# Last four-tile piece of the FFN down projection: Strassen-style products for the left half of the columns, resident split weights for the right half

A Trainium2 kernel in Tile, reviewed for correctness before it was run.

## The reference

~~~python
import math
import numpy as np
import jax
import jax.numpy as jnp
from jax import lax
D_MODEL = 2048
BATCH = 1
SEQ = 256
DEPTH = 1
GLA_HEADS = 4
GLA_KW = D_MODEL // 2
GLA_VW = D_MODEL
GLA_DK = GLA_KW // GLA_HEADS
GLA_DV = GLA_VW // GLA_HEADS
GATE_RANK = 16
GATE_NORM = 16.0
CHUNK = 64
CONV_W = D_MODEL
CONV_K = 3
FFN_HIDDEN = 4 * D_MODEL
EPS = 1e-6
kernel_name = "hybrid_gla_shortconv_gated_merge"
_WIDTHS = (GLA_KW, GLA_KW, GLA_VW, GLA_VW, GATE_RANK, CONV_W, CONV_W, CONV_W, D_MODEL, D_MODEL)
IN_COLS = GLA_KW * 2 + GLA_VW * 2 + GATE_RANK + CONV_W * 3 + D_MODEL * 2
def rms_norm(x, g):
    xf = x.astype(jnp.float32)
    y = xf * lax.rsqrt(jnp.mean(xf * xf, axis=-1, keepdims=True) + EPS)
    return (y * g.astype(jnp.float32)).astype(x.dtype)
def _to_chunks(t):
    b, s, h, d = t.shape
    return jnp.transpose(t.reshape(b, s // CHUNK, CHUNK, h, d), (1, 0, 3, 2, 4))
def gla_chunked(q, k, v, log_a):
    b, s, h, dv = v.shape
    dk = q.shape[-1]
    qc = _to_chunks(q.astype(jnp.float32) * (dk ** -0.5))
    kc = _to_chunks(k.astype(jnp.float32))
    vc = _to_chunks(v.astype(jnp.float32))
    gc = _to_chunks(log_a.astype(jnp.float32))
    causal = jnp.tril(jnp.ones((CHUNK, CHUNK), dtype=bool))
    def step(state, inp):
        q_c, k_c, v_c, g_c = inp
        cum = jnp.cumsum(g_c, axis=2)
        last = cum[:, :, -1:, :]
        inter = jnp.einsum('bhtd,bhde->bhte', q_c * jnp.exp(cum), state)
        diff = cum[:, :, :, None, :] - cum[:, :, None, :, :]
        decay = jnp.exp(jnp.where(causal[None, None, :, :, None], diff, -jnp.inf))
        scores = jnp.einsum('bhtd,bhsd,bhtsd->bhts', q_c, k_c, decay)
        intra = jnp.einsum('bhts,bhse->bhte', scores, v_c)
        new_state = state * jnp.exp(last[:, :, 0, :, None]) + jnp.einsum(
            'bhcd,bhce->bhde', k_c * jnp.exp(last - cum), v_c)
        return new_state, inter + intra
    state0 = jnp.zeros((b, h, dk, dv), jnp.float32)
    _, out = lax.scan(step, state0, (qc, kc, vc, gc))
    return jnp.transpose(out, (1, 0, 3, 2, 4)).reshape(b, s, h, dv)
def causal_depthwise_conv(u, w):
    c = u.shape[-1]
    return lax.conv_general_dilated(
        u, w.reshape(CONV_K, 1, c).astype(u.dtype), window_strides=(1,),
        padding=((CONV_K - 1, 0),), dimension_numbers=('NWC', 'WIO', 'NWC'),
        feature_group_count=c)
def setup_inputs(seed: int = 0) -> dict:
    key = jax.random.key(seed)
    ks = jax.random.split(key, 20)
    n = jax.random.normal
    f = jnp.float32
    return {
        "x": n(ks[0], (BATCH, SEQ, D_MODEL), f),
        "g_mix": 1.0 + 0.02 * n(ks[1], (DEPTH, D_MODEL), f),
        "w_in": n(ks[2], (DEPTH, D_MODEL, IN_COLS), f) * D_MODEL ** -0.5,
        "w_gate_up": n(ks[3], (DEPTH, GATE_RANK, GLA_KW), f) * GATE_RANK ** -0.5,
        "b_gate": 0.02 * n(ks[4], (DEPTH, GLA_KW), f),
        "g_gla_norm": 1.0 + 0.02 * n(ks[5], (DEPTH, GLA_DV), f),
        "w_gla_out": n(ks[6], (DEPTH, GLA_VW, D_MODEL), f) * GLA_VW ** -0.5,
        "conv_w": n(ks[7], (DEPTH, CONV_K, CONV_W), f) * CONV_K ** -0.5,
        "w_conv_out": n(ks[8], (DEPTH, CONV_W, D_MODEL), f) * CONV_W ** -0.5,
        "w_o": n(ks[9], (DEPTH, D_MODEL, D_MODEL), f) * D_MODEL ** -0.5,
        "g_ffn": 1.0 + 0.02 * n(ks[10], (DEPTH, D_MODEL), f),
        "w_ffn_up": n(ks[11], (DEPTH, D_MODEL, FFN_HIDDEN), f) * D_MODEL ** -0.5,
        "w_ffn_down": n(ks[12], (DEPTH, FFN_HIDDEN, D_MODEL), f) * FFN_HIDDEN ** -0.5,
        "g_final": 1.0 + 0.02 * n(ks[13], (D_MODEL,), f),
    }
def reference(x, g_mix, w_in, w_gate_up, b_gate, g_gla_norm, w_gla_out, conv_w,
              w_conv_out, w_o, g_ffn, w_ffn_up, w_ffn_down, g_final):
    b, s, _ = x.shape
    splits = np.cumsum(_WIDTHS)[:-1].tolist()
    for l in range(DEPTH):
        h = rms_norm(x, g_mix[l])
        proj = jnp.einsum('bsd,dn->bsn', h, w_in[l])
        (q, k, v, r, lr, cb, cc, cx, ga, gb) = jnp.split(proj, splits, axis=-1)
        gate_pre = jnp.einsum('bsr,rk->bsk', lr, w_gate_up[l]) + b_gate[l]
        log_a = jax.nn.log_sigmoid(gate_pre.astype(jnp.float32)) / GATE_NORM
        o = gla_chunked(q.reshape(b, s, GLA_HEADS, GLA_DK),
                        k.reshape(b, s, GLA_HEADS, GLA_DK),
                        v.reshape(b, s, GLA_HEADS, GLA_DV),
                        log_a.reshape(b, s, GLA_HEADS, GLA_DK))
        o = rms_norm(o, g_gla_norm[l]).reshape(b, s, GLA_VW).astype(x.dtype)
        y_a = jnp.einsum('bse,ed->bsd', o * jax.nn.silu(r), w_gla_out[l])
        u = causal_depthwise_conv(cc * cx, conv_w[l])
        y_b = jnp.einsum('bsc,cd->bsd', cb * u, w_conv_out[l])
        merged = jax.nn.sigmoid(ga) * y_a + jax.nn.sigmoid(gb) * y_b
        x = x + jnp.einsum('bsd,de->bse', merged, w_o[l])
        h2 = rms_norm(x, g_ffn[l])
        hid = jnp.square(jax.nn.relu(jnp.einsum('bsd,df->bsf', h2, w_ffn_up[l])))
        x = x + jnp.einsum('bsf,fd->bsd', hid, w_ffn_down[l])
    return rms_norm(x, g_final)
_drawn_inputs = setup_inputs
def setup_inputs(seed=0):
    import zlib
    import numpy as np
    out = dict(_drawn_inputs(seed))
    spreads = {}
    factors = {'b_gate': 8.0, 'g_gla_norm': 8.0, 'g_ffn': 3.448, 'g_final': 2.781}
    for name, (base, spread) in spreads.items():
        noise = np.random.default_rng([zlib.crc32(name.encode()), seed]).standard_normal(out[name].shape)
        drawn = base * np.exp(spread * noise) if base else spread * noise
        out[name] = jnp.asarray(drawn.astype(out[name].dtype))
    for name, factor in factors.items():
        out[name] = (out[name] * factor).astype(out[name].dtype)
    return out
~~~

## The kernel before

This version passed the check below.

Parts that the change does not touch are left out, as marked.

~~~python
from contextlib import ExitStack
import concourse.bass as bass
import concourse.tile as tile
from concourse import mybir
from concourse._compat import with_exitstack
F32 = mybir.dt.float32
F32R = mybir.dt.float32r
U8 = mybir.dt.uint8
AF = mybir.ActivationFunctionType
ALU = mybir.AluOpType
PSUM = bass.MemoryType.PSUM
P = 128
T = 256
D = 2048
KT = D // P
EPS = 1e-6
HEADS = 4
GATE_NORM = 16.0
LEVELS = (4, 8, 16, 32, 64)
NM = len(LEVELS) * 64 + 128 + 3 * 64
PIECES = (12, 12, 12, 12, 12, 4)
@with_exitstack
def block_kernel(ctx, tc, xT, wq, wk, wlr, wv, wr, wcb, wcc, wcx, wga, wgb, wgu,
                 wgla, wconv, wo, wup, wdown, cols, gfin, consts, masks, out):
    nc = tc.nc
    cpool = ctx.enter_context(tc.tile_pool(name="cpool", bufs=1))
    apool = ctx.enter_context(tc.tile_pool(name="apool", bufs=1))
    bpool = ctx.enter_context(tc.tile_pool(name="bpool", bufs=1))
    wst = ctx.enter_context(tc.tile_pool(name="wst", bufs=4))
    wsp = ctx.enter_context(tc.tile_pool(name="wsp", bufs=5))
    p1 = ExitStack()
    tp = p1.enter_context(tc.tile_pool(name="tp", bufs=2))
    scp = p1.enter_context(tc.tile_pool(name="scp", bufs=1))
    psx = ExitStack()
    mmp = psx.enter_context(tc.tile_pool(name="mmp", bufs=4, space=PSUM))
    auxp = psx.enter_context(tc.tile_pool(name="auxp", bufs=3, space=PSUM))
    stp = psx.enter_context(tc.tile_pool(name="stp", bufs=1, space=PSUM))
    def wsplit(src):
        st = wst.tile([P, 2048], F32, tag="wst", name="wst_t")
        nc.sync.dma_start(out=st, in_=src)
        halves = []
        for hf in range(2):
            s = st[:, hf * 1024:(hf + 1) * 1024]
            hi = wsp.tile([P, 1024], F32R, tag="whi", name="whi")
            lo = wsp.tile([P, 1024], F32R, tag="wlo", name="wlo")
# ... lines 46 to 61 left out
    def ws_product(src, act, before_tail=None):
        halves = wsplit(src)
        ps = mmp.tile([P, 512], F32, tag="mm", name="ps_mm")
# ... lines 65 to 72 left out
    def total(mc, out_t):
        main, corr = mc
        c = tp.tile([P, T], F32, tag="corr", name="corr")
# ... lines 76 to 78 left out
    def tmp(tag, bufs=2, w=T):
        return tp.tile([P, w], F32, tag=tag, name=tag, bufs=bufs)
# ... lines 81 to 83 left out
    def rsqrt_mean(ms, shape, tag, tag_t, bufs=2, pool=None):
        y = (pool or tp).tile(shape, F32, tag=tag, name=tag, bufs=bufs)
        t = (pool or tp).tile(shape, F32, tag=tag_t, name=tag_t, bufs=bufs)
# ... lines 87 to 92 left out
    SLOTS = {"hraw": 3, "x": 2, "st": 1, "ev": 2}
    a2 = [apool.tile([P, 2, 512], F32R, tag=tag, name="A2", bufs=n) for tag, n in SLOTS.items() for _ in range(n)]
    A = [a2[i // 2][:, i % 2, :] for i in range(KT)]
    B = [bpool.tile([P, 512], F32R, tag=f"B{i}", name=f"B{i}") for i in range(KT)]
    colt = cpool.tile([P, 84], F32, name="colt")
# ... lines 98 to 102 left out
    warm = cpool.tile([P, 2], F32, name="warm")
    nc.vector.memset(warm, 1.0)
    nc.scalar.copy(out=warm[:, 1:2], in_=warm[:, 0:1])
    rstd = scp.tile([P, T], F32, name="rstd")
    rcol = cpool.tile([P, 2], F32, name="rcol")
    cst = cpool.tile([P, 256], F32, name="cst")
    ident, ones = cst[:, 0:128], cst[:, 128:256]
    mask = scp.tile([P, NM], U8, name="mask")
    sc = [scp.tile([P, 3, P], F32, tag=f"sc{h}", name=f"sc{h}") for h in range(HEADS)]
    p2 = ExitStack()
    glp = p2.enter_context(tc.tile_pool(name="glp", bufs=1))
    qt = glp.tile([P, 8, T], F32, name="qt")
    kt_ = glp.tile([P, 8, T], F32, name="kt_")
    cum = glp.tile([P, 8, T], F32, name="cum")
    clast = glp.tile([P, 8], F32, name="clast")
    lrT = glp.tile([65, T], F32, name="lrT")
    def qk_evac(mc, dst, scale):
        s = total(mc, tmp("t0"))
        if scale is None:
            nc.vector.tensor_mul(out=dst, in0=s, in1=rstd)
        else:
            nc.vector.scalar_tensor_tensor(out=dst, in0=s, scalar=scale, in1=rstd, op0=ALU.mult, op1=ALU.mult)
    NF = 3
    with tc.tile_pool(name="xpool", bufs=1) as xpool:
        wl_st = xpool.tile([P, KT, 48], F32, name="wl_st")
        wl = xpool.tile([P, KT, 48], F32R, name="wl")
        fst = [wst.tile([P, 2048], F32, tag="wst", name="wst_t") for _ in range(NF)]
        fps = [mmp.tile([P, 512], F32, tag="mm", name="ps_mm") for _ in range(NF)]
        fsp = {}
        xts = []
        for g in range(4):
            xt = xpool.tile([P, 4, T], F32, tag=f"xt{g}", name=f"xt{g}")
            xts.append(xt)
            nx = 2 if g == 0 else 4
            nc.sync.dma_start(out=xt[:, :nx, :], in_=xT[g][:, :nx, :])
            for j in range(NF):
                nc.sync.dma_start(out=fst[j][:, g * 512:(g + 1) * 512], in_=wq[j][:, g * 512:(g + 1) * 512])
                if j == 0 and nx < 4:
                    nc.sync.dma_start(out=xt[:, nx:, :], in_=xT[g][:, nx:, :])
            for i in range(4):
                kt = g * 4 + i
                gc = g_mix[:, kt:kt + 1]
                nc.scalar.activation(A[kt][:, :T], xt[:, i, :], AF.Copy, scale=gc)
                nc.vector.scalar_tensor_tensor(out=A[kt][:, T:], in0=xt[:, i, :], scalar=gc,
                                               in1=A[kt][:, :T].bitcast(F32), op0=ALU.mult, op1=ALU.subtract)
            for j in range(NF):
                if g % 2 == 0:
                    fsp[j] = (wsp.tile([P, 1024], F32R, tag="whi", name="whi"),
                              wsp.tile([P, 1024], F32R, tag="wlo", name="wlo"))
                hi, lo = fsp[j]
                q4 = slice((g % 2) * 512, (g % 2 + 1) * 512)
                ws = fst[j][:, g * 512:(g + 1) * 512]
                nc.scalar.copy(out=hi[:, q4], in_=ws)
                nc.vector.tensor_sub(out=lo[:, q4], in0=ws, in1=hi[:, q4].bitcast(F32))
                ws_group(fps[j], fsp[j], A, g * 4, g * 4 + 4)
        nc.sync.dma_start(out=wl_st, in_=wlr)
        nc.sync.dma_start(out=cst, in_=consts)
        nc.scalar.copy(out=wl, in_=wl_st)
        nc.vector.tensor_sub(out=wl[:, :, 32:48], in0=wl_st[:, :, 0:16], in1=wl[:, :, 0:16].bitcast(F32))
        ps = mmp.tile([48, 512], F32, tag="mm", name="ps_lr")
        for kt in range(KT):
            nc.tensor.matmul(ps, lhsT=wl[:, kt, :], rhs=A[kt], start=(kt == 0), stop=(kt == KT - 1))
        st = stp.tile([P, T], F32, tag="st", name="st_x")
        acc = cum[:, 0:2, :]
        for g in range(8):
            xv = xts[g // 2][:, (g % 2) * 2:(g % 2) * 2 + 2, :]
            if g == 0:
                nc.scalar.activation(acc, xv, AF.Square)
            else:
                sq = cum[:, 2 + g % 3 * 2:4 + g % 3 * 2, :]
                nc.scalar.activation(sq, xv, AF.Square)
                nc.vector.tensor_add(out=acc, in0=acc, in1=sq)
        nc.vector.tensor_add(out=acc[:, 0, :], in0=acc[:, 0, :], in1=acc[:, 1, :])
        nc.tensor.matmul(st, lhsT=ones, rhs=acc[:, 0, :], start=True, stop=True)
        ms = tmp("ms", 1)
        nc.vector.tensor_scalar(out=ms, in0=st, scalar1=1.0 / D, scalar2=EPS, op0=ALU.mult, op1=ALU.add)
        r1 = rsqrt_mean(ms, [P, T], "t2", "t1")
        nc.vector.tensor_copy(out=rstd, in_=r1)
        for j in range(NF):
            qk_evac((fps[j][:, :T], fps[j][:, T:]), qt[:, j, :], 1.0 / 16.0)
        lc = tmp("t1")[:48, :]
        nc.scalar.copy(out=lc, in_=ps[:, T:])
        nc.vector.memset(lrT, 1.0)
        nc.vector.tensor_add(out=lc, in0=ps[:, :T], in1=lc)
        nc.vector.tensor_mul(out=lrT[:48, :], in0=lc, in1=rstd[:48, :])
    with tc.tile_pool(name="p2a", bufs=1) as p2a:
        wgu_t = p2a.tile([65, 1024], F32, name="wgu_t")
        nc.scalar.dma_start(out=wgu_t, in_=wgu)
        maskf = p2a.tile([P, NM], F32, name="maskf")
        nc.scalar.dma_start(out=maskf, in_=masks)
        def gate(jj):
            pgs, abs_ = [], []
            for j in (2 * jj, 2 * jj + 1):
                pg = auxp.tile([P, 2, T], F32, tag="aux", name="pg")
                for i in range(2):
                    d = 2 * j + i
                    nc.tensor.matmul(pg[:, i, :], lhsT=wgu_t[:, d * P:(d + 1) * P], rhs=lrT, start=True, stop=True)
                pg = pg.rearrange("p i t -> p (i t)")
                ab = p2a.tile([P, 512], F32, tag="ab", name="ab", bufs=2)
                nc.scalar.activation(ab, pg, AF.Abs)
                nc.scalar.activation(ab, ab, AF.Exp, scale=-1.0)
                pgs.append(pg)
                abs_.append(ab)
            for i in range(2):
                j = 2 * jj + i
# ... lines 208 to 225 left out
        for m in range(2):
            pt = auxp.tile([P, P], F32, tag="aux", name="pt_r")
            nc.tensor.transpose(pt, rstd[:, m * P:(m + 1) * P], ident)
            nc.vector.tensor_copy(out=rcol[:, m:m + 1], in_=pt[:, 0:1])
    gtp = p2.enter_context(tc.tile_pool(name="gtp", bufs=2))
    def score_level(hd, li):
# ... lines 232 to 235 left out
        e = gtp.tile([P, n, 2 * h], F32, tag="e", name="e")
# ... lines 237 to 239 left out
        ef = e.rearrange("p n w -> p (n w)")
        nc.scalar.activation(ef, ef, AF.Exp, scale=1.0 / GATE_NORM)
        ktl = gtp.tile([P, 2, T], F32, tag="ktl", name="ktl")
        nc.vector.tensor_mul(out=ktl.rearrange("p j t -> p (j t)"), in0=ef,
                             in1=kt_[:, 2 * hd:2 * hd + 2, :].rearrange("p j t -> p (j t)"))
        qtl = gtp.tile([P, 2, P], F32, tag="qtl", name="qtl")
# ... lines 246 to 249 left out
    def score_level_mm(hd, li, ktl, qtl):
        h = LEVELS[li]
        sp = auxp.tile([P, 2, 64], F32, tag="aux", name="sp")
        rows = 64 if h == 64 else P
        for m in range(2):
            for dt in range(2):
# ... lines 256 to 264 left out
    def score_rest(hd):
# ... lines 266 to 270 left out
        pr = gtp.tile([P, 2, 640], F32, tag="pr", name="pr", bufs=1)
# ... lines 272 to 274 left out
        e1 = gtp.tile([P, T], F32, tag="e1", name="e1", bufs=1)
        e2 = gtp.tile([P, P, 2], F32, tag="e2", name="e2", bufs=1)
        k0 = gtp.tile([P, P], F32, tag="k0", name="k0", bufs=1)
        t1 = gtp.tile([P, T], F32, tag="qtl", name="t1")
        nc.vector.tensor_sub(out=e1, in0=c2[:, :, 1], in1=c2[:, :, 0])
        nc.vector.tensor_sub(out=e2, in0=c4[:, :, 2:4], in1=c4[:, :, 1:2].broadcast_to([P, P, 2]))
        nc.scalar.activation(e1, e1, AF.Exp, scale=1.0 / GATE_NORM)
        nc.scalar.activation(e2, e2, AF.Exp, scale=1.0 / GATE_NORM)
        nc.vector.tensor_mul(out=t1, in0=e1, in1=q2[:, :, 1])
        nc.vector.tensor_mul(out=pr[:, :, 256:384], in0=t1.rearrange("p (j n) -> p j n", j=2),
# ... lines 285 to 287 left out
        for i in range(2):
            kk = k0 if i == 0 else k4[:, :, 1]
            nc.vector.tensor_mul(out=pr[:, :, 384 + i * P:512 + i * P].rearrange("p j (n w) -> p j n w", w=2),
                                 in0=e2.rearrange("p (j n) w -> p j n w", j=2),
                                 in1=kk.rearrange("p (j n) -> p j n", j=2).unsqueeze(3).broadcast_to([P, 2, 64, 2]))
        nc.vector.tensor_add(out=pr[:, 0, :], in0=pr[:, 0, :], in1=pr[:, 1, :])
        e = gtp.tile([P, 2, 2, P], F32, tag="e", name="ex")
        for dt in range(2):
            j = 2 * hd + dt
            nc.scalar.activation(e[:, 0, dt, :], cum[:, j, :P], AF.Exp, scale=-1.0 / GATE_NORM,
                                 bias=clast[:, j:j + 1])
        nc.scalar.activation(e[:, 1, :, :], cum[:, 2 * hd:2 * hd + 2, P:], AF.Exp, scale=1.0 / GATE_NORM)
        nc.vector.tensor_mul(out=e[:, 0, :, :], in0=e[:, 0, :, :], in1=kt_[:, 2 * hd:2 * hd + 2, :P])
        nc.vector.tensor_mul(out=e[:, 1, :, :], in0=e[:, 1, :, :], in1=qt[:, 2 * hd:2 * hd + 2, P:])
        return pr, e
    def score_rest_mm(hd, pr, e):
        sp = auxp.tile([P, 512], F32, tag="aux", name="spd")
        nc.tensor.matmul(sp, lhsT=ones, rhs=pr[:, 0, 0:512], start=True, stop=True)
        sp2 = auxp.tile([P, P], F32, tag="aux", name="spd2")
        nc.tensor.matmul(sp2, lhsT=ones, rhs=pr[:, 0, 512:640], start=True, stop=True)
        mo = len(LEVELS) * 64
        for m in range(2):
# ... lines 310 to 318 left out
        sx = auxp.tile([P, P], F32, tag="aux", name="spx")
# ... lines 320 to 323 left out
    for hd in range(HEADS):
        units.append((hd, None))
        units += [(hd, li) for li in range(len(LEVELS))]
    ready = []
    def next_unit():
        if ready:
            hd, li, ops = ready.pop(0)
            if li is None:
                score_rest_mm(hd, *ops)
            else:
                score_level_mm(hd, li, *ops)
        if units:
            hd, li = units.pop(0)
            ready.append((hd, li, score_rest(hd) if li is None else score_level(hd, li)))
    pz = [scp.tile([P, T + 2], F32, name=f"pz{i}") for i in range(2)]
    for p_ in pz:
        nc.vector.memset(p_[:, :2], 0.0)
    for i in range(KT):
# ... lines 342 to 350 left out
        w3 = cw[:, i * 3:i * 3 + 3]
        nc.scalar.activation(u, p_[:, 0:T], AF.Copy, scale=w3[:, 0:1])
        nc.vector.scalar_tensor_tensor(out=u, in0=p_[:, 1:T + 1], scalar=w3[:, 1:2], in1=u, op0=ALU.mult, op1=ALU.add)
        nc.vector.scalar_tensor_tensor(out=u, in0=p_[:, 2:T + 2], scalar=w3[:, 2:3], in1=u, op0=ALU.mult, op1=ALU.add)
# ... lines 355 to 362 left out
    vp = p3.enter_context(tc.tile_pool(name="vp", bufs=1))
    v = vp.tile([P, 2, D], F32, tag="v", name="v")
    def xs_matmuls(pss, act, kt, hi, lo, n):
        for m in range(2):
            ah = act[kt][:, m * P:(m + 1) * P]
            al = act[kt][:, T + m * P:T + (m + 1) * P]
            nc.tensor.matmul(pss[m], lhsT=ah, rhs=hi, start=(kt == 0), stop=False)
            nc.tensor.matmul(pss[m], lhsT=ah, rhs=lo, start=False, stop=False)
            nc.tensor.matmul(pss[m], lhsT=al, rhs=hi, start=False, stop=(kt == n - 1))
    def xs_product(srcs, act):
        pss = [mmp.tile([P, 512], F32, tag="mm", name="ps_xs") for _ in range(2)]
        for kg, src in enumerate(srcs):
            halves = wsplit(src)
            for kk in range(4):
                hi, lo = halves[kk // 2]
                sl = slice((kk % 2) * 512, (kk % 2 + 1) * 512)
                xs_matmuls(pss, act, kg * 4 + kk, hi[:, sl], lo[:, sl], len(srcs) * 4)
        return pss
    def xb_product(w, c, act):
        pss = [mmp.tile([P, 512], F32, tag="mm", name="ps_xb") for _ in range(2)]
        views = [ps.rearrange("p (b n) -> p b n", b=4) for ps in pss]
        for kg in range(4):
            st = wst.tile([P, 4, 512], F32, tag="wst", name="wst_t")
            nc.sync.dma_start(out=st, in_=w[4 * c:4 * c + 4, :, kg * 512:(kg + 1) * 512].rearrange("b p f -> p b f"))
            for hf in range(2):
                sh = st[:, :, hf * 256:(hf + 1) * 256]
                hi = wsp.tile([P, 4, 256], F32R, tag="whi", name="whi")
                lo = wsp.tile([P, 4, 256], F32R, tag="wlo", name="wlo")
                nc.scalar.copy(out=hi, in_=sh)
                nc.vector.tensor_sub(out=lo, in0=sh, in1=hi.bitcast(F32))
                for k2 in range(2):
                    sl = slice(k2 * P, (k2 + 1) * P)
                    xs_matmuls(views, act, kg * 4 + hf * 2 + k2, hi[:, :, sl], lo[:, :, sl], KT)
        return pss
    for c in range(4):
# ... lines 398 to 401 left out
    tb = vp.tile([P, 2, D], F32, name="tb")
    def gate_chunk(w, c, dst):
        pss = xb_product(w, c, A)
        for m in range(2):
            nc.scalar.activation(dst[m], pss[m], AF.Sigmoid, scale=rcol[:, m:m + 1])
    def gla_out(hd, dvs, os):
        if os is None:
            os = (vp.tile([P, 4, T], F32, tag="o", name="o", bufs=2),
                  vp.tile([P, T], F32, tag="ss", name="ss", bufs=2))
        o, ssum = os
        for dv in dvs:
            po = auxp.tile([P, T], F32, tag="aux", name="po")
            vs = slice(hd * 512 + dv * P, hd * 512 + (dv + 1) * P)
            nc.tensor.matmul(po, lhsT=v[:, 0, vs], rhs=sc[hd][:, 0:2, :].rearrange("p b t -> p (b t)"),
                             start=True, stop=False)
            nc.tensor.matmul(po[:, P:], lhsT=v[:, 1, vs], rhs=sc[hd][:, 2, :], start=False, stop=True)
            nc.vector.tensor_copy(out=o[:, dv, :], in_=po)
            if dv == 0:
                nc.scalar.activation(ssum, po, AF.Square)
            else:
                sq2 = tmp("t1")
                nc.scalar.activation(sq2, po, AF.Square)
                nc.vector.tensor_add(out=ssum, in0=ssum, in1=sq2)
        return os
    def gla_norm(o, ssum):
        st = stp.tile([P, T], F32, tag="st", name="st_o")
        nc.tensor.matmul(st, lhsT=ones, rhs=ssum, start=True, stop=True)
        ms = tmp("ms", 1)
        nc.vector.tensor_scalar(out=ms, in0=st, scalar1=1.0 / 512, scalar2=EPS, op0=ALU.mult, op1=ALU.add)
        ro = rsqrt_mean(ms, [P, T], "t2", "t1")
        for dv in range(4):
# ... lines 433 to 435 left out
    for c in range(4):
        cs = slice(c * 512, (c + 1) * 512)
        sg = [vp.tile([P, 512], F32, tag="half", name="sgb", bufs=3) for _ in range(2)]
# ... lines 439 to 445 left out
    for hd in range(HEADS):
        for dv in range(4):
# ... lines 448 to 456 left out
            if hd < HEADS - 1 and dv < 2:
                nxt = gla_out(hd + 1, [2 * dv, 2 * dv + 1], nxt if dv else None)
            if hd < HEADS - 1 and dv == 2:
                gla_norm(*nxt)
        if hd < HEADS - 1:
            o, ssum = nxt
    sga = vp.tile([P, 2, D], F32, tag="v", name="sga")
    for c in range(4):
        gate_chunk(wga, c, [sga[:, m, c * 512:(c + 1) * 512] for m in range(2)])
    def turn(c, mg):
        for b in range(4):
            pt = auxp.tile([P, 2, P], F32, tag="aux", name="pt_m")
# ... lines 469 to 472 left out
    for c in range(4):
# ... lines 474 to 477 left out
        mg = [vp.tile([P, 512], F32, tag="half", name="mg", bufs=3) for _ in range(2)]
        for m in range(2):
            nc.vector.tensor_mul(out=mg[m], in0=pss[m], in1=sga[:, m, cs])
            nc.vector.tensor_add(out=mg[m], in0=mg[m], in1=tb[:, m, cs])
        waiting.append((c, mg))
    first = ws_product(wo[0], A, lambda: turn(*waiting.pop()))
    p3.close()
    p1.close()
    tp = ctx.enter_context(tc.tile_pool(name="tp2", bufs=2))
    mp = ctx.enter_context(tc.tile_pool(name="mp", bufs=1))
    xtok = mp.tile([P, 2, D], F32, name="xtok")
    def to_tokens(i, xn):
        pt = auxp.tile([P, 2, P], F32, tag="aux", name="pt_x")
        for m in range(2):
            nc.tensor.transpose(pt[:, m, :], xn[:, m * P:(m + 1) * P], ident)
        nc.scalar.copy(out=xtok[:, :, i * P:(i + 1) * P], in_=pt)
    for i in range(KT):
        xr = tp.tile([P, 512], F32, tag="both", name="xr", bufs=2)[:, :T]
        nc.scalar.dma_start(out=xr, in_=xT[i // 4, :, i % 4, :])
        main, corr = ws_product(wo[i], A) if i else first
        xn = tmp("t0")
        nc.vector.tensor_add(out=xr, in0=corr, in1=xr)
        nc.vector.tensor_add(out=xn, in0=main, in1=xr)
        gc = g_ffn[:, i:i + 1]
        nc.scalar.activation(B[i][:, :T], xn, AF.Copy, scale=gc)
        nc.vector.scalar_tensor_tensor(out=B[i][:, T:], in0=xn, scalar=gc, in1=B[i][:, :T].bitcast(F32),
                                       op0=ALU.mult, op1=ALU.subtract)
        if i < KT - 1:
            to_tokens(i, xn)
    def to_rstd2(m, hf):
        junk = apool.tile([P, 1024], F32, tag="ev", name="junk", bufs=2)
        nc.scalar.activation(junk, xtok[:, m, hf * 1024:(hf + 1) * 1024], AF.Square,
                             accum_out=sq4[:, 2 * m + hf:2 * m + hf + 1])
    sq4 = cpool.tile([P, 4], F32, name="sq4")
    sq1 = cpool.tile([P, 2], F32, name="sq1")
    ms2 = cpool.tile([P, 2], F32, name="ms2")
    rs2 = cpool.tile([P, 2], F32, name="rs2")
    ssq = cpool.tile([P, 2, 5], F32, name="ssq")
    sqf = cpool.tile([P, 2], F32, name="sqf")
    msf = cpool.tile([P, 2], F32, name="msf")
    def up_product(src, ps, dst):
        halves = wsplit(src)
        for hf in range(2):
            ws_group(ps, halves[hf], B, 8 * hf, 8 * hf + 8)
        both = tp.tile([P, 512], F32, tag="both", name="both", bufs=2)
        nc.scalar.copy(out=both, in_=ps)
        h = tmp("t0")
        nc.vector.tensor_add(out=h, in0=both[:, :T], in1=both[:, T:])
        nc.scalar.activation(h, h, AF.Relu)
        nc.scalar.activation(dst, h, AF.Square)
    def hidden_tile():
        return apool.tile([P, 2, 2, 2, P], F32, tag="hraw", name="hraw", bufs=3)
# ... lines 530 to 532 left out
    up_product(wup[0], mmp.tile([P, 512], F32, tag="mm", name="ps_mm"), hcol(hid0, 0))
    to_tokens(KT - 1, xn)
    psx.close()
    ps7 = ctx.enter_context(tc.tile_pool(name="ps7", bufs=1, space=PSUM))
    FREE = ("f", "q1", "q6", "q7")
    def bank(tag):
        return ps7.tile([P, 512], F32, tag=tag, name="ps_" + tag)
    def residual_scale():
        nc.vector.tensor_add(out=sq1, in0=sq4[:, 0::2], in1=sq4[:, 1::2])
        nc.vector.tensor_scalar(out=ms2, in0=sq1, scalar1=1.0 / D, scalar2=EPS, op0=ALU.mult, op1=ALU.add)
        nc.vector.reciprocal(out=rs2, in_=ms2)
        for m in range(2):
            nc.vector.tensor_scalar(out=xtok[:, m, :], in0=xtok[:, m, :], scalar1=ms2[:, m:m + 1], scalar2=None,
                                    op0=ALU.mult)
    def operands(hr, sums):
        ah = mp.tile([P, 4, T], F32R, tag="ah", name="ah", bufs=3)
        al = mp.tile([P, 4, T], F32R, tag="al", name="al", bufs=3)
        hv = hr.rearrange("p a b m t -> p (a b) (m t)")
        nc.scalar.copy(out=ah, in_=hv)
        nc.vector.tensor_sub(out=al, in0=hv, in1=ah.bitcast(F32))
        if not sums:
            return ah, al, None, None
        a11, a21, a12, a22 = hr[:, :, 0, 0, :], hr[:, :, 0, 1, :], hr[:, :, 1, 0, :], hr[:, :, 1, 1, :]
        st = apool.tile([P, 2, 4, P], F32, tag="st", name="st_s", bufs=1)
        nc.vector.tensor_sub(out=st[:, :, 0, :], in0=a21, in1=a22)
        nc.vector.tensor_sub(out=st[:, :, 2, :], in0=a11, in1=a21)
        nc.vector.tensor_sub(out=st[:, :, 1, :], in0=st[:, :, 0, :], in1=a11)
        nc.vector.tensor_add(out=st[:, :, 3, :], in0=a12, in1=st[:, :, 1, :])
        sh = mp.tile([P, 2, 4, P], F32R, tag="sh", name="sh", bufs=3)
        sl = mp.tile([P, 2, 4, P], F32R, tag="sl", name="sl", bufs=3)
        nc.scalar.copy(out=sh, in_=st)
        nc.vector.tensor_sub(out=sl, in0=st, in1=sh.bitcast(F32))
        return ah, al, sh, sl
    A11, A12, A22 = (0, 0), (1, 0), (1, 1)
    S5, S2, S3, S4 = range(4)
    def left(ops, kp, which):
        ah, al, sh, sl = ops
        if isinstance(which, tuple):
            i, m = which
            return tuple(a[:, 2 * kp + i, m * P:(m + 1) * P] for a in (ah, al))
        return sh[:, kp, which, :], sl[:, kp, which, :]
    def down_src(kt, n):
        return wdown[(kt // KT * 4 + n) * 4 + kt % KT // 4]
    def s_tiles(kt, g, ops, qs, first, last):
        raw = []
        for n in (2 * g, 2 * g + 1):
            st = wst.tile([P, 2, 2, 512], F32, tag="wst", name="wst_t")
            nc.sync.dma_start(out=st.rearrange("p a b n -> p (a b n)"), in_=down_src(kt, n))
            raw.append(st)
        b11, b21, b12, b22 = (r[:, :, i, :] for r in raw for i in range(2))
        q1, q2, q3, q4, q5, q6, q7 = qs
        def step(src, which, ps):
            hi = wsp.tile([P, 2, 512], F32R, tag="whi", name="whi")
            lo = wsp.tile([P, 2, 512], F32R, tag="wlo", name="wlo")
            nc.scalar.copy(out=hi, in_=src)
            nc.vector.tensor_sub(out=lo, in0=src, in1=hi.bitcast(F32))
            for kp in range(2):
                lh, ll = left(ops, kp, which)
                nc.tensor.matmul(ps, lhsT=lh, rhs=hi[:, kp, :], start=first and kp == 0, stop=False)
                nc.tensor.matmul(ps, lhsT=lh, rhs=lo[:, kp, :], start=False, stop=False)
                nc.tensor.matmul(ps, lhsT=ll, rhs=hi[:, kp, :], start=False, stop=last and kp == 1)
        step(b11, A11, q1)
        yield
        step(b21, A12, q2)
# ... lines 597 to 599 left out
        x1, x2 = (apool.tile([P, 2, 512], F32, tag="x", name="x", bufs=2) for _ in range(2))
# ... lines 601 to 603 left out
        nc.vector.tensor_add(out=b12, in0=b12, in1=b22)
        step(b12, S3, q7)
        yield
        nc.vector.tensor_add(out=x2, in0=x1, in1=b22)
        step(x2, S2, q6)
        yield
        nc.vector.tensor_add(out=b21, in0=x2, in1=b21)
        step(b21, A22, q4)
        yield
    def s_banks():
        q23 = ps7.tile([P, 1024], F32, tag="q23", name="ps_q23")
        q45 = ps7.tile([P, 1024], F32, tag="q45", name="ps_q45")
        return q23, q45, (bank("q1"), q23[:, :512], q23[:, 512:], q45[:, :512], q45[:, 512:], bank("q6"), bank("q7"))
    def s_evac(banks, g):
        q23, q45, (q1, _, _, _, q5, q6, q7) = banks
        z1, z2 = (xtok[:, m, g * 1024:(g + 1) * 1024] for m in range(2))
        c = apool.tile([P, 1024], F32, tag="ev", name="c15", bufs=2)
        u = apool.tile([P, 1024], F32, tag="ev", name="u23", bufs=2)
        u2, u3 = u[:, :512], u[:, 512:]
        nc.scalar.copy(out=c[:, :512], in_=q1)
        nc.scalar.copy(out=c[:, 512:], in_=q5)
        nc.vector.tensor_add(out=z1, in0=q23, in1=z1)
        nc.vector.tensor_add(out=u2, in0=q6, in1=c[:, :512])
        nc.vector.tensor_add(out=u3, in0=q7, in1=u2)
        nc.vector.tensor_add(out=z2, in0=q45, in1=z2)
        nc.vector.tensor_sub(out=c[:, 512:], in0=c[:, 512:], in1=u2)
        nc.vector.tensor_add(out=z1, in0=z1, in1=c)
        nc.vector.tensor_add(out=z2[:, :512], in0=z2[:, :512], in1=u3)
        nc.vector.tensor_sub(out=z2[:, 512:], in0=z2[:, 512:], in1=u3)
    def plain_mm(ps, m, ops, i, hi, lo, start, stop):
        ah, al = (a[:, i, m * P:(m + 1) * P] for a in ops[:2])
        nc.tensor.matmul(ps, lhsT=ah, rhs=hi, start=start, stop=False)
        nc.tensor.matmul(ps, lhsT=ah, rhs=lo, start=False, stop=False)
        nc.tensor.matmul(ps, lhsT=al, rhs=hi, start=False, stop=stop)
    def plain_down(base, pops, g, after):
        pss = {(n, m): bank(FREE[2 * n + m]) for n in range(2) for m in range(2)}
        for j, ops in enumerate(pops):
            for n in range(2):
                halves = wsplit(down_src(base + 4 * j, 2 * g + n))
                for i in range(4):
                    hi, lo = halves[i // 2]
                    cs = slice((i % 2) * 512, (i % 2 + 1) * 512)
                    for m in range(2):
                        plain_mm(pss[n, m], m, ops, i, hi[:, cs], lo[:, cs], j == 0 and i == 0,
                                 j == len(pops) - 1 and i == 3)
            after(j)
        for (n, m), ps in pss.items():
            xs = xtok[:, m, g * 1024 + n * 512:g * 1024 + (n + 1) * 512]
            nc.vector.tensor_add(out=xs, in0=ps, in1=xs)
    def up_piece(p, between=None):
        hid = []
        for j in range(PIECES[p]):
            if p == j == 0:
                hid.append(hid0)
                continue
            if j % 4 == 0:
                hid.append(hidden_tile())
            if between:
                between(j)
            up_product(wup[sum(PIECES[:p]) + j], bank("f" if between else FREE[j % 4]), hcol(hid[j // 4], j % 4))
            if p == 0 and 2 <= j < 6:
                to_rstd2((j - 2) // 2, j % 2)
            if p == 0 and j == 6:
                residual_scale()
        return hid
    LAST = len(PIECES) - 1
    last = sum(PIECES[:LAST])
    wres = {}
    def keep(n):
        if n < 2:
            st = wst.tile([P, 2048], F32, tag="wst", name="wst_t")
            nc.sync.dma_start(out=st, in_=down_src(last, n))
            for i in range(4):
                hi, lo = B[8 * n + 2 * i], B[8 * n + 2 * i + 1]
                ws = st[:, i * 512:(i + 1) * 512]
                nc.scalar.copy(out=hi, in_=ws)
                nc.vector.tensor_sub(out=lo, in0=ws, in1=hi.bitcast(F32))
                wres[n, i] = hi, lo
        else:
            for hf, (hi, lo) in enumerate(wsplit(down_src(last, n))):
                for i in range(2):
                    wres[n, 2 * hf + i] = hi[:, i * 512:(i + 1) * 512], lo[:, i * 512:(i + 1) * 512]
    ops = [operands(h, True) for h in up_piece(0)]
    for p in range(LAST):
        base = sum(PIECES[:p])
        banks = s_banks()
        nd = len(ops)
        steps = [s_tiles(base + 4 * d, 0, ops[d], banks[2], d == 0, d == nd - 1) for d in range(nd)]
        todo = [st for st in steps for _ in range(7)]
        ups = PIECES[p + 1]
        done = [0]
        def run(upto):
            while done[0] < upto:
                next(todo[done[0]])
                done[0] += 1
        hid = up_piece(p + 1, lambda j: run(len(todo) * j // ups))
        run(len(todo))
        s_evac(banks, 0)
        nops = []
        def after(j):
            if j < len(hid):
                nops.append(operands(hid[j], p + 1 < LAST))
            if p == LAST - 1 and j < 2:
                keep(j)
        plain_down(base, ops, 1, after)
        ops = nops
    gf = [apool.tile([P, 2, 512], F32, tag="x", name="gf", bufs=2) for _ in range(2)]
    for i in range(2):
        nc.scalar.dma_start(out=gf[i].rearrange("p c n -> p (c n)"), in_=gfin[:, i * 1024:(i + 1) * 1024])
    def down_evac(ps, m, c0, w, k):
        xs = xtok[:, m, c0:c0 + w]
        nc.vector.tensor_add(out=xs, in0=ps, in1=xs)
        jk = apool.tile([P, 512], F32, tag="ev", name="jk", bufs=2)
        nc.scalar.activation(jk[:, :w], xs, AF.Square, scale=rs2[:, m:m + 1], accum_out=ssq[:, m, k:k + 1])
        if k < 3:
            nc.vector.tensor_mul(out=xs, in0=xs, in1=gf[c0 // 1024][:, c0 // 512 % 2, :w])
    def final_norm(m):
        nc.vector.tensor_reduce(out=sqf[:, m:m + 1], in_=ssq[:, m, :4 + m], op=ALU.add, axis=mybir.AxisListType.X)
        nc.vector.tensor_scalar(out=msf[:, m:m + 1], in0=sqf[:, m:m + 1], scalar1=1.0 / D, scalar2=EPS,
                                op0=ALU.mult, op1=ALU.add)
        rf = rsqrt_mean(msf[:, m:m + 1], [P, 1], "rf", "rf_t", 2, cpool)
        nc.vector.tensor_mul(out=rf, in0=rf, in1=rs2[:, m:m + 1])
        for c in (3, 0, 2, 1):
            xs = xtok[:, m, c * 512:(c + 1) * 512]
            if c == 3:
                nc.vector.scalar_tensor_tensor(out=xs, in0=xs, scalar=rf, in1=gf[1][:, 1, :],
                                               op0=ALU.mult, op1=ALU.mult)
            elif c == 2:
                nc.vector.tensor_scalar(out=xs, in0=xs, scalar1=rf, scalar2=None, op0=ALU.mult)
            else:
                nc.scalar.activation(xs, xs, AF.Copy, scale=rf)
            eng = nc.sync if c >= 2 else nc.scalar
            eng.dma_start(out=out[m * P:(m + 1) * P, c * 512:(c + 1) * 512], in_=xs)
    for n in (2, 3):
        keep(n)
    nc.scalar.activation(warm[:, 1:2], rs2[:, 0:1], AF.Sqrt)
    NL = PIECES[LAST]
    for m in range(2):
        for c0, cw_ in ((0, 512), (512, 512), (1024, 512)) + (((1536, 512),) if m == 0 else ((1536, 256), (1792, 256))):
            n, k = c0 // 512, c0 // 512 + (c0 % 512) // 256
            ps = bank(FREE[(4 * m + k) % 4])[:, :cw_]
            cs = slice(c0 % 512, c0 % 512 + cw_)
            for kt in range(NL):
                hi, lo = wres[n, kt]
                plain_mm(ps, m, ops[kt // 4], kt % 4, hi[:, cs], lo[:, cs], kt == 0, kt == NL - 1)
            down_evac(ps, m, c0, cw_, k)
        final_norm(m)
def _stationary(np, w):
    k, n = w.shape
    return np.ascontiguousarray(
        w.reshape(k // 2048, 16, 128, n // 128, 128).transpose(3, 0, 2, 1, 4)).reshape(-1, 128, 2048)
def _moving(np, w):
    k, n = w.shape
    return np.ascontiguousarray(
        w.reshape(k // 2048, 4, 4, 128, n // 512, 512).transpose(0, 4, 1, 3, 2, 5)).reshape(-1, 128, 2048)
def kernel(**inputs):
    import numpy as np
    import concourse.bacc as bacc
    from concourse.bass_utils import run_bass_kernel_spmd
    inp = {n: np.asarray(a) for n, a in inputs.items()}
    w_in = inp["w_in"][0]
    parts, c0 = {}, 0
    for name, wd in (("q", 1024), ("k", 1024), ("v", 2048), ("r", 2048), ("lr", 16), ("cb", 2048), ("cc", 2048),
                     ("cx", 2048), ("ga", 2048), ("gb", 2048)):
        parts[name] = w_in[:, c0:c0 + wd]
        c0 += wd
    a = {}
    a["xT"] = np.ascontiguousarray(inp["x"][0].T.reshape(4, 4, 128, 256).transpose(0, 2, 1, 3))
    for name in ("q", "k"):
        a["w" + name] = _stationary(np, parts[name])
    wlr = np.zeros((128, 16, 48), np.float32)
    wlr[:, :, :16] = parts["lr"].reshape(16, 128, 16).transpose(1, 0, 2)
    a["wlr"] = wlr
    a["wv"] = _moving(np, parts["v"])
    for name in ("r", "cb", "cc", "cx", "ga", "gb"):
        a["w" + name] = _stationary(np, parts[name])
    wgu = np.zeros((65, 1024), np.float32)
# ... lines 781 to 796 left out
    for h in LEVELS:
        tp = np.arange(64)
        tt = ((tp // h) * 2 * h + h + tp % h)[None, :]
        ms.append((s // (2 * h) == tt // (2 * h)) & (s % (2 * h) < h))
    ms.append(s == t)
    tp = np.arange(64)[None, :]
    ms.append(s == 2 * tp)
    ms += [s == 4 * (tp // 2) + i for i in range(2)]
    a["masks"] = np.concatenate(ms, axis=1).astype(np.float32)
    nc = bacc.Bacc("TRN2", target_bir_lowering=False, num_devices=1)
    args = [nc.dram_tensor(f"in_{n}", v.shape, mybir.dt.from_np(v.dtype), kind="ExternalInput").ap()
            for n, v in a.items()]
    args.append(nc.dram_tensor("out_dram", (T, D), F32, kind="ExternalOutput").ap())
# ... lines 810 to 814 left out
~~~

## The change

The last piece of the down projection was computed with plain three-term products for all 2048 output columns. The new version uses the seven-product scheme of the earlier pieces (`s_tiles`, `s_evac`) for columns 0 to 1023. Only columns 1024 to 2047 stay plain, from weights split ahead of time into the free `B` tiles. The squares and the final gain of the left half move into `down_squares`, so that only the right half remains in the per-row tail before `final_norm`.

~~~diff
--- before.py
+++ after.py
@@ -669,21 +669,16 @@
     LAST = len(PIECES) - 1
     last = sum(PIECES[:LAST])
     wres = {}
     def keep(n):
-        if n < 2:
-            st = wst.tile([P, 2048], F32, tag="wst", name="wst_t")
-            nc.sync.dma_start(out=st, in_=down_src(last, n))
-            for i in range(4):
-                hi, lo = B[8 * n + 2 * i], B[8 * n + 2 * i + 1]
-                ws = st[:, i * 512:(i + 1) * 512]
-                nc.scalar.copy(out=hi, in_=ws)
-                nc.vector.tensor_sub(out=lo, in0=ws, in1=hi.bitcast(F32))
-                wres[n, i] = hi, lo
-        else:
-            for hf, (hi, lo) in enumerate(wsplit(down_src(last, n))):
-                for i in range(2):
-                    wres[n, 2 * hf + i] = hi[:, i * 512:(i + 1) * 512], lo[:, i * 512:(i + 1) * 512]
+        st = wst.tile([P, 2048], F32, tag="wst", name="wst_t")
+        nc.sync.dma_start(out=st, in_=down_src(last, n))
+        for i in range(4):
+            hi, lo = B[8 * (n - 2) + 2 * i], B[8 * (n - 2) + 2 * i + 1]
+            ws = st[:, i * 512:(i + 1) * 512]
+            nc.scalar.copy(out=hi, in_=ws)
+            nc.vector.tensor_sub(out=lo, in0=ws, in1=hi.bitcast(F32))
+            wres[n, i] = hi, lo
     ops = [operands(h, True) for h in up_piece(0)]
     for p in range(LAST):
         base = sum(PIECES[:p])
         banks = s_banks()
@@ -701,11 +696,11 @@
         s_evac(banks, 0)
         nops = []
         def after(j):
             if j < len(hid):
-                nops.append(operands(hid[j], p + 1 < LAST))
+                nops.append(operands(hid[j], True))
             if p == LAST - 1 and j < 2:
-                keep(j)
+                keep(2 + j)
         plain_down(base, ops, 1, after)
         ops = nops
     gf = [apool.tile([P, 2, 512], F32, tag="x", name="gf", bufs=2) for _ in range(2)]
     for i in range(2):
@@ -716,8 +711,14 @@
         jk = apool.tile([P, 512], F32, tag="ev", name="jk", bufs=2)
         nc.scalar.activation(jk[:, :w], xs, AF.Square, scale=rs2[:, m:m + 1], accum_out=ssq[:, m, k:k + 1])
         if k < 3:
             nc.vector.tensor_mul(out=xs, in0=xs, in1=gf[c0 // 1024][:, c0 // 512 % 2, :w])
+    def down_squares(m):
+        for k in range(2):
+            xs = xtok[:, m, k * 512:(k + 1) * 512]
+            jk = apool.tile([P, 512], F32, tag="ev", name="jk", bufs=2)
+            nc.scalar.activation(jk, xs, AF.Square, scale=rs2[:, m:m + 1], accum_out=ssq[:, m, k:k + 1])
+            nc.vector.tensor_mul(out=xs, in0=xs, in1=gf[0][:, k, :])
     def final_norm(m):
         nc.vector.tensor_reduce(out=sqf[:, m:m + 1], in_=ssq[:, m, :4 + m], op=ALU.add, axis=mybir.AxisListType.X)
         nc.vector.tensor_scalar(out=msf[:, m:m + 1], in0=sqf[:, m:m + 1], scalar1=1.0 / D, scalar2=EPS,
                                 op0=ALU.mult, op1=ALU.add)
@@ -733,16 +734,20 @@
             else:
                 nc.scalar.activation(xs, xs, AF.Copy, scale=rf)
             eng = nc.sync if c >= 2 else nc.scalar
             eng.dma_start(out=out[m * P:(m + 1) * P, c * 512:(c + 1) * 512], in_=xs)
-    for n in (2, 3):
-        keep(n)
+    banks = s_banks()
+    for _ in s_tiles(last, 0, ops[0], banks[2], True, True):
+        pass
+    s_evac(banks, 0)
+    for m in range(2):
+        down_squares(m)
     nc.scalar.activation(warm[:, 1:2], rs2[:, 0:1], AF.Sqrt)
     NL = PIECES[LAST]
     for m in range(2):
-        for c0, cw_ in ((0, 512), (512, 512), (1024, 512)) + (((1536, 512),) if m == 0 else ((1536, 256), (1792, 256))):
+        for c0, cw_ in ((1024, 512),) + (((1536, 512),) if m == 0 else ((1536, 256), (1792, 256))):
             n, k = c0 // 512, c0 // 512 + (c0 % 512) // 256
-            ps = bank(FREE[(4 * m + k) % 4])[:, :cw_]
+            ps = bank(("f", "q1", "q6", "q7", "f")[2 * m + k - 2])[:, :cw_]
             cs = slice(c0 % 512, c0 % 512 + cw_)
             for kt in range(NL):
                 hi, lo = wres[n, kt]
                 plain_mm(ps, m, ops[kt // 4], kt % 4, hi[:, cs], lo[:, cs], kt == 0, kt == NL - 1)
~~~

## The check

The check is the build for the chip, then a run in the instruction-level simulator with its race detector on. The run must end, and the outputs must be finite and agree with the reference within bounds. The ways it can end:

A. it passes
B. a data race: two accesses to the same memory (SBUF, PSUM or DRAM) that nothing orders, a PSUM bank conflict among them
C. a semaphore race: a wait that different increments can meet, or an increment or clear that is not ordered with a wait and can change what the wait sees
D. deadlock or hang: instructions wait on each other for ever, whether the build finds the cycle, the simulator stops, or the run times out
E. NaN or inf turns up in an output or on the way
F. wrong values: finite, but they differ from the reference by more than the check allows
G. a read of memory that was never written or still holds another tile's data, or an access out of bounds
H. the build refuses the kernel: no space, an operand or instruction that the hardware rules do not allow, or a check of the builder such as low-precision accumulation
I. the chip stops the program with an error

## The review, before the run

**PSUM banks.** `ps7` has one buffer per tag: `q23` and `q45` take two banks each, and `q1`, `f`, `q6`, `q7` one each, eight in all. The new `s_banks()` reuses `q1`, `q6` and `q7` after `plain_down` evacuated them through `tensor_add(out=xs, in0=ps, in1=xs)`. The tail index `2 * m + k - 2` gives 0, 1 for m=0 (k=2, 3) and 2, 3, 4 for m=1 (k=2, 3, 4). That is f, q1, q6, q7, f, in range, and the second `f` follows the evacuation of the first. Safe.

**Accumulation flags.** With `first` and `last` both True, each of the seven products starts at kp=0 and stops at kp=1. Each product has its own bank. Safe.

**Resident weights.** `keep(2 + j)` runs for j=0, 1 in the last `plain_down`, which has three operand sets. It writes `B[8 * (n - 2) + ...]`, indices 0 to 15. The last readers of `B` are the `up_product` calls of `up_piece(LAST)`, already issued. `wres[n, kt]` is read only for n=2, 3. Safe.

**Operands.** `operands(hid[j], True)` now fills `sh` and `sl` for the last piece, which `left` needs. These tags have three slots, and the displaced `ops[0]` set has finished its `s_tiles` steps and its j=0 plain matmuls. The single `st` slot is used as in earlier pieces. Safe.

**Squares.** `ssq` columns 0 and 1 come from `down_squares`, 2 and 3 (and 4 for m=1) from `down_evac`. `final_norm` reads `:4 + m`. Each gain is applied once: k<2 in `down_squares`, k=2 in `down_evac`, chunk 3 in `final_norm`. Safe.

**Staging.** `wst` has four slots and `s_tiles` takes two. The `ev` tag has two slots, taken by `c15` and `u23` and then by the `jk` tiles after `s_evac` is done with them. Safe.

**The `x` tag of `apool`: least trust.** It has two slots. The gain tiles take both: `gf = [apool.tile([P, 2, 512], F32, tag="x", name="gf", bufs=2) for _ in range(2)]`, each filled by `nc.scalar.dma_start(out=gf[i]...)`. Formerly no `s_tiles` ran after that point, so the tag was free for the rest of the kernel.

Now `for _ in s_tiles(last, 0, ops[0], banks[2], True, True)` follows those loads. Inside it, `x1, x2 = (apool.tile([P, 2, 512], F32, tag="x", name="x", bufs=2) for _ in range(2))` asks for two more tiles of the tag. Slots of one tag are granted in the order of first writes in the code, so the two `gf` loads come first. That makes four tiles for two slots, and x1 must wait until `gf[0]` or `gf[1]` is released.

- `gf[0]` is released after its last reader, `nc.vector.tensor_mul(out=xs, in0=xs, in1=gf[0][:, k, :])` in `down_squares(1)`.
- That reader needs `xtok[:, m, 0:1024]` after `s_evac(banks, 0)`.
- `s_evac` reads q6, which is produced by `step(x2, S2, q6)`.
- x2 is built by `tensor_add(out=x2, in0=x1, in1=b22)`, so it needs x1, which waits for the slot.

`gf[1]` gives no way out either: its readers are `down_evac` for k=2 and `final_norm`. `final_norm(0)` sums the `ssq` columns that `down_squares` writes, so it too comes after x1 and x2.

The cycle is closed and does not depend on timing. Reordering other ready work cannot break it, because the grant order within the tag is fixed. Slot allocation should find it while building, before any data moves. Loading `gf` after the `s_tiles` call, or giving it its own tag if space allows, would remove it.

**Numerics.** The seven-product scheme is already used for the first five pieces, so one more should stay within bounds.

Chances: A 3%, B 1%, C 0.5%, D 92%, E 0.5%, F 1%, G 1%, H 1%, I 0%.

Forecast: D

## The result

The version deadlocked.

~~~text
DeadlockException: Deadlock detected!
Tile x_14624 (needed by I-14626, InstTensorTensor from kernel.py::601) is waiting for a slot of tag 'x' (without tag= or offset=, a tile's tag is its name) of pool 'apool' (bufs=2); all of that tag's slots are held by gf_14581, gf_14582.
If the tiles on a line above must be live at the same time, raise bufs= for their tag or give some of them another tag.
  line 815, in kernel: with tile.TileContext(nc) as tc:
~~~

## The repair

A later version passed the same check. Against the failing version:

~~~diff
--- before.py
+++ after.py
@@ -696,19 +696,19 @@
         s_evac(banks, 0)
         nops = []
         def after(j):
             if j < len(hid):
                 nops.append(operands(hid[j], True))
             if p == LAST - 1 and j < 2:
                 keep(2 + j)
         plain_down(base, ops, 1, after)
         ops = nops
-    gf = [apool.tile([P, 2, 512], F32, tag="x", name="gf", bufs=2) for _ in range(2)]
+    gf = [apool.tile([P, 2, 512], F32, tag="hraw", name="gf", bufs=3) for _ in range(2)]
     for i in range(2):
         nc.scalar.dma_start(out=gf[i].rearrange("p c n -> p (c n)"), in_=gfin[:, i * 1024:(i + 1) * 1024])
     def down_evac(ps, m, c0, w, k):
         xs = xtok[:, m, c0:c0 + w]
         nc.vector.tensor_add(out=xs, in0=ps, in1=xs)
         jk = apool.tile([P, 512], F32, tag="ev", name="jk", bufs=2)
         nc.scalar.activation(jk[:, :w], xs, AF.Square, scale=rs2[:, m:m + 1], accum_out=ssq[:, m, k:k + 1])
         if k < 3:
             nc.vector.tensor_mul(out=xs, in0=xs, in1=gf[c0 // 1024][:, c0 // 512 % 2, :w])
~~~

## Why

The fault is a slot cycle in tag `x` of `apool`, which has `bufs=2`.

**The holders come first in code order.** After the loop over pieces the kernel has `gf = [apool.tile([P, 2, 512], F32, tag="x", name="gf", bufs=2) for _ in range(2)]`. Both tiles are first written by the two `nc.scalar.dma_start(out=gf[i]...)` loads just below. Those writes take both slots. They are gf_14581 and gf_14582 in the message.

**The waiter comes later.** The change adds `for _ in s_tiles(last, 0, ops[0], banks[2], True, True):` after the loads. Inside it, `x1, x2 = (apool.tile([P, 2, 512], F32, tag="x", name="x", bufs=2) for _ in range(2))` asks for two more tiles of the same tag. The message says that x_14624 needs a slot for an InstTensorTensor at kernel.py::601. That line stands in the left-out stretch (601 to 603) directly after the `x1, x2` line. The only printed allocation with name `x` is that one, so the waiter is one of the two. It is most likely x1, since x2's printed write, `tensor_add(out=x2, in0=x1, in1=b22)`, comes later and reads x1.

**Why the holders cannot let go.** A slot is released after the last reader.
- `gf[0]` is last read by `nc.vector.tensor_mul(out=xs, in0=xs, in1=gf[0][:, k, :])` in `down_squares(1)`.
- That reads `xtok` columns that `s_evac(banks, 0)` writes.
- `s_evac` adds `q6`, which `step(x2, S2, q6)` produces, and x2 needs x1.
- `gf[1]` is read by `down_evac` at k=2 and by `final_norm`. `final_norm(0)` reduces `ssq[:, m, :4 + m]`, whose columns 0 and 1 come from `down_squares`.

So x waits for gf, and each gf waits for results that need x. Slots go by the order of first writes within a tag, so reordering other ready work cannot help.

The version before had the same `gf` line and passed. There, the last `s_tiles` call stood before the `gf` loads, so nothing asked for tag `x` afterwards.

**The repair** is the single changed line: `gf` moves to `tag="hraw"`, `bufs=3`. Tag `x` then serves only x1 and x2 in this part of the kernel.

In this part of the kernel `hraw` holds the hidden tiles from `hidden_tile()`. Their last readers are inside `operands(...)`, called directly for the first piece and from `after(j)` during `plain_down` for the later ones, ahead of the `gf` loads and independent of `gf`. No `hidden_tile()` call follows. A `gf` tile is 2 × 512 fp32 and a hidden tile 2 × 2 × 2 × 128 fp32, both 1024 elements per partition, so the slot size does not grow.

This removes the cycle itself and does not merely quiet the report. Nothing else differs in the printed diff, so the seven-product tail, `keep`, `down_squares` and the bank choice were not what stopped the build.

Not settled: the contents of lines 601 to 603, and whether x_14624 is x1 by name.

## On a chip

The build stopped, so there was no program to load and the fault could do no harm on a chip in this form. Were the same waits written out by hand, they would never be met and the kernel would hang; the Trainium skill, page "Debugging Trainium Hangs", lists an unsatisfiable set of dependencies as a cause of hangs.

## The review in hindsight

The forecast was right, and so was the cause. The deciding step was to count four tiles of tag `x` against two slots, and then to ask for each holder whether its last reader could run without the waiter. The review followed `gf[0]` through `down_squares`, `s_evac`, `q6` and x2 back to x1, and closed the other exit by showing that `gf[1]` waits on `final_norm(0)`, which reads `ssq` columns written by `down_squares`. The message names the same tag, the same holders and a line directly after the `x1, x2` allocation.

The two cures it offered, loading `gf` after the `s_tiles` call or giving it its own tag, are not run. The repair borrowed the idle tag `hraw` instead, which the review did not mention although its hidden tiles are dead by then and equal in size.

## What to carry to other kernels

When a call to an existing helper is added late in a kernel, list every tag the helper allocates from and look for long-lived tiles that borrowed those tags because they used to be idle. For each tag, write the tiles in order of first write, count them against `bufs`, and check that at least one holder's last reader does not depend on the tile that waits. Before lending a tag to a long-lived tile, confirm that no later code that its last reader depends on asks for it; a tag whose earlier users are all finished, with slots of the same size, served here.
